# A change to a kernel

A Trainium2 kernel in raw Bass. Each change is traced through the code before it is run; then its result is given, and at the end why.

## The inputs

From the reference program:

~~~python
D_MODEL = 1024
BATCH = 1
SEQ = 256
DEPTH = 2
M_HEADS = 4
M_QK_DIM = 128
M_V_DIM = 256
M_QK_WIDTH = M_HEADS * M_QK_DIM
M_V_WIDTH = M_HEADS * M_V_DIM
M_CHUNK = 64
CONV_K = 4
A_Q_HEADS = 16
A_KV_HEADS = 4
A_HEAD_DIM = 64
A_GROUP = A_Q_HEADS // A_KV_HEADS
A_Q_WIDTH = A_Q_HEADS * A_HEAD_DIM
A_KV_WIDTH = A_KV_HEADS * A_HEAD_DIM
WINDOW = 128
N_BUCKETS = 32
MAX_DISTANCE = 128
D_FF = 4 * D_MODEL
EPS = 1e-6
IN_SIZES = (2 * M_QK_WIDTH, M_V_WIDTH, M_V_WIDTH, M_HEADS, M_HEADS,
            A_Q_WIDTH, A_KV_WIDTH, A_KV_WIDTH, D_MODEL, D_MODEL)
N_IN = sum(IN_SIZES)
DEPTH_2 = 1
HEAD_DIM = 64
N_HEADS_MOBA = 8
N_HEADS_SB = 8
W_MOBA = N_HEADS_MOBA * HEAD_DIM
W_SB = N_HEADS_SB * HEAD_DIM
MOBA_BLOCK = 256
MOBA_TOPK = 3
Q_CHUNK = 128
PEER_HEADS = 8
PEER_NKEYS = 128
PEER_N_EXPERTS = PEER_NKEYS * PEER_NKEYS
PEER_QDIM = 256
PEER_HALF = PEER_QDIM // 2
PEER_TOPK = 16
PEER_TOK_CHUNK = 128
RMS_EPS = 1e-6
IN_WIDTH = sum(IN_SPLITS)
_drawn_inputs = setup_inputs
def setup_inputs(seed=0):
    out = dict(first_inputs(seed))
    for name, value in second_inputs(seed + 1).items():
        if name != "x":
            out[name + "_2"] = value
    return out
def setup_inputs(seed=0):
    import zlib
    import numpy as np
    out = dict(_drawn_inputs(seed))
    spreads = {}
    factors = {'conv_b': 3.53,
     'b_igate': 64.0,
     'attn_sinks': 3.911,
     'norm1_g_2': 3.935,
     'norm2_g_2': 17.102,
     'final_norm_g_2': 27.971}
    for name, (base, spread) in spreads.items():
        noise = np.random.default_rng([zlib.crc32(name.encode()), seed]).standard_normal(out[name].shape)
        drawn = base * np.exp(spread * noise) if base else spread * noise
        out[name] = __import__('jax').numpy.asarray(drawn.astype(out[name].dtype))
    for name, factor in factors.items():
        out[name] = (out[name] * factor).astype(out[name].dtype)
    return out
~~~

## The kernel

This version passes the check below. Parts that the changes do not touch are left out, as marked.

~~~python
from contextlib import ExitStack, contextmanager
import numpy as np
import concourse.bass as bass
from concourse import mybir
F32 = mybir.dt.float32
F32R = mybir.dt.float32r
U32 = mybir.dt.uint32
I32 = mybir.dt.int32
ALU = mybir.AluOpType
ACT = mybir.ActivationFunctionType
X = mybir.AxisListType.X
P = 128
D, SEQ, DEPTH = 1024, 256, 2
TT = SEQ // P
KT = D // P
EPS = 1e-6
NEG = -1.0e30
LOWEST = -3.0e38
M_HEADS, M_DK, M_DV = 4, 128, 256
A_HEADS, A_KV, A_DH = 16, 4, 64
# ... lines 21 to 28 left out
P_HEADS, P_KEYS, P_TOP = 8, 128, 16
HP = 2 * P_HEADS
SLOTS = P_HEADS * P_TOP
# ... lines 32 to 37 left out
ITEMS = TT * SLOTS
# ... lines 39 to 42 left out
def route_after(g):
    first = {1: 3, 2: 14, 3: 24}.get(g, P_TOP * (g - 2) + 4)
# ... lines 45 to 47 left out
def ring_places():
    places = []
    for n in range(ITEMS):
        last = {p: m for m, p in enumerate(places)}
# ... lines 52 to 143 left out
        elif name in t_in:
# ... lines 145 to 147 left out
        elif name in f_of:
# ... lines 149 to 162 left out
        elif name in t_in:
# ... lines 164 to 206 left out
    def mark(self, name, key=0, by=1):
        assert (name, self.scope, key) not in self.where, (name, key)
        self.total[name] = self.total.get(name, 0) + by
        self.where[name, self.scope, key] = self.total[name]
        return by
    def at(self, name, key=0, scope=None):
        return self.known.where[name, self.scope if scope is None else scope, key] if self.known else 1
# ... lines 214 to 220 left out
def build(nc, A, out, known):
    counts = Counts(known)
    ctx = ExitStack()
    at, mark = counts.at, counts.mark
    S = {name: ctx.enter_context(nc.semaphore(name)) for name in SIGNALS}
    with ctx:
# ... lines 227 to 232 left out
        xa_hi, xa_lo, xb_hi, xb_lo = xa[:, 0], xa[:, 1], xb[:, 0], xb[:, 1]
# ... lines 234 to 286 left out
        ak = view("ak", o, 2 * A_KV * SEQ)[:, 0:A_KV * SEQ].rearrange("p (j t) -> p j t", j=A_KV)
# ... lines 288 to 292 left out
        att_banks = ctx.enter_context(nc.psum_tensor("att", [P, 4, 512], F32))
        att = [att_banks[:, b, :] for b in range(4)]
# ... lines 295 to 308 left out
        def area(name, at, size):
            return arena[:, used[name][0] + at:used[name][0] + at + size]
# ... lines 311 to 325 left out
        queries = area("ga", 0, 2 * QUERY_RING * SEQ).rearrange("p (h t) -> p h t", h=2 * QUERY_RING)
        rank = [area(n_, 0, HP * P_KEYS).rearrange("p (h n) -> p h n", h=HP) for n_ in ("qk", "mqk")]
        g_last = area("mv", 0, D)
        expert = area("mv", D, TT * SLOTS).bitcast(U32)
        weight = area("mv", D + TT * SLOTS, TT * SLOTS)
        dots = area("mv", D + 2 * TT * SLOTS, TT * SLOTS)
        iota_i, iota16 = area("ak", 0, P_TOP).bitcast(I32), area("ak", P_TOP, P_TOP)
        top_s = area("ak", 32, 2 * P_TOP).rearrange("p (i k) -> p i k", i=2)
        top_i = area("ak", 64, 2 * P_TOP).bitcast(U32).rearrange("p (i k) -> p i k", i=2)
        top_f = area("ak", 96, 2 * P_TOP).rearrange("p (i k) -> p i k", i=2)
        pos = area("ak", 128, P_TOP).bitcast(U32)
        pos_i = area("ak", 144, 2 * P_TOP).bitcast(U32).rearrange("p (i k) -> p i k", i=2)
        pos_f = area("ak", 176, 2 * P_TOP).rearrange("p (i k) -> p i k", i=2)
        both_f = area("ak", 208, 2 * P_TOP).rearrange("p (i k) -> p i k", i=2)
        expert_f = area("ak", 240, P_TOP)
        cand = area("ak", 256, P_TOP * P_TOP).rearrange("p (a b) -> p a b", a=P_TOP)
# ... lines 342 to 347 stand in the diff
        q0, q1, q2 = SLOT[QUERY0], SLOT[QUERY0 + 1], (QUERY0 + 2) % RING
        def slot_rows(i):
            return [row_over("w_hi", i), row_over("w_lo", i)]
        rows_ring = slot_rows(q2) + [area("mo", 0, ROW), row_over("xa", 0), row_over("xa", 1)]
        rows_ring += [raw[HOME[QUERY0 + h]] for h in range(2, P_HEADS)]
# ... lines 353 to 363 left out
        def sync_program(sp):
# ... lines 365 to 373 left out
            for l in range(DEPTH):
                counts.scope = l
                for u, unit in enumerate(units):
                    if unit == ("mqk", 2, "F"):
                        if l > 0:
                            sp.wait_ge(S["gate_lo"], at("gate_lo", 0, l - 1))
                        sp.dma_start(gate_raw[:], A["gates"][l].rearrange("p (k n) -> p k n", k=KT)).then_inc(
# ... lines 381 to 384 left out
                    elif unit == ("wo", 0, "T"):
                        sp.wait_ge(S["turned"], at("turned", ("hm", KT - 1)))
# ... lines 387 to 402 left out
            for u, unit in enumerate(units2):
                if unit == ("mix", 0, "T"):
                    sp.wait_ge(S["pair_done"], at("pair_done", STEPS[-1]))
                    sp.dma_start(g_peer, rows_of(A["norm2_g_2"])).then_inc(S["g_loaded"], mark("g_loaded", "n2", 16))
                    sp.dma_start(g_last, rows_of(A["final_norm_g_2"].rearrange("(o d) -> o d", o=1))).then_inc(
                        S["g_last_loaded"], mark("g_last_loaded", 0, 16))
                    sp.wait_ge(S["x_lo"], at("x_lo", ("y2", KT - 1)))
# ... lines 410 to 456 left out
        def unit_f(banks, s, xh, xl, key, turned=None, between=lambda: None):
# ... lines 458 to 467 left out
        def unit_wide(banks, s, x2, key, between=lambda: None):
# ... lines 469 to 477 left out
        def unit_y(banks, s, xh, xl, key, turned=None):
            h, lw = whi(s, "F"), wlo(s, "F")
            for b in range(2):
                for n_ in range(2):
                    for k in range(4):
# ... lines 483 to 485 left out
                        m = passes(banks[b][:, n_ * SEQ:(n_ + 1) * SEQ], h[:, kk, n_ * P:(n_ + 1) * P],
                                   lw[:, kk, n_ * P:(n_ + 1) * P], xh[:, kk, :], xl[:, kk, :], k == 0, k == 3)
            m.then_inc(S["unit_done"], mark("unit_done", key))
        def unit_v(banks, s, xh, xl, key):
            h, lw = whi(s, "F"), wlo(s, "F")
            for t in range(TT):
                for k in range(8):
                    tok = slice(t * P, (t + 1) * P)
                    m = passes(banks[0][:, t * 256:(t + 1) * 256], xh[:, k, tok], xl[:, k, tok],
                               h[:, k, :], lw[:, k, :], k == 0, k == 7)
            m.then_inc(S["unit_done"], mark("unit_done", key))
        def half_t(banks, s, xh, xl, t, k0, first, last, ks=range(4)):
            h, lw = whi(s, "T"), wlo(s, "T")
            tok = slice(t * P, (t + 1) * P)
            for k in ks:
# ... lines 501 to 507 stand in the diff
                    if normed:
                        pe.wait_ge(S["x_lo"], at("x_lo", (normed, t, n_)))
                    if in_halves and t == n_ == 0:
                        half_t(b, s, xh, xl, t, k0[n_], first[n_], last[n_], range(2))
# ... lines 512 to 518 stand in the diff
                    if t == 0:
                        m.then_inc(S["tile_done"], mark("tile_done", (tag, n_)))
                    else:
                        m.then_inc(S["unit_done"], mark("unit_done", ("u", u)))
        def unit_t(banks, s, xh, xl, k0, first, last, key, between=lambda: None):
            for t in range(TT):
                if t == 1:
                    between()
                m = half_t(banks, s, xh, xl, t, k0, first, last)
# ... lines 528 to 532 left out
        def norm_act(act, tag, t):
# ... lines 534 to 537 left out
            elif tag == "last":
# ... lines 539 to 543 left out
        def norm_pool(pool, tag, t):
            pool.wait_ge(S["ssq_ready"], at("ssq_ready", (tag, t)))
            nc.gpsimd.tensor_tensor(rstd[:, t:t + 1], ssq[:, t:t + 1], eps_d[:, 0:1], ALU.add).then_inc(
                S["ms_ready"], mark("ms_ready", (tag, t)))
            pool.wait_ge(S["ms_ready"], at("ms_ready", (tag, t)))
            nc.gpsimd.tensor_tensor(rstd[:, t:t + 1], rstd[:, t:t + 1], minus_half[:, 0:1], ALU.pow).then_inc(
                S["rstd_ready"], mark("rstd_ready", (tag, t)))
        def norm_dve(dve, tag, t, g):
            dve.wait_ge(S["rstd_ready"], at("rstd_ready", (tag, t)))
            for b in range(2):
# ... lines 554 to 561 stand in the diff
                if k % 4 == 3:
                    m.then_inc(S["turned"], mark("turned", (tag, t, k // 4)))
        def tile_act(act, dst_hi, tag, t):
            for b in range(2):
                act.wait_ge(S["turned"], at("turned", (tag, t, b)))
                nc.scalar.copy(dst_hi[:, 4 * b:4 * b + 4, t * P:(t + 1) * P], att[2 * t + b][:].rearrange("p (k n) -> p k n", k=4)).then_inc(
                    S["x_hi"], mark("x_hi", (tag, t, b)))
        def tile_dve(dve, dst_hi, dst_lo, tag, t, halves=range(2)):
            for b in halves:
                dve.wait_ge(S["x_hi"], at("x_hi", (tag, t, b)))
                nc.vector.tensor_tensor(dst_lo[:, 4 * b:4 * b + 4, t * P:(t + 1) * P], att[2 * t + b][:].rearrange("p (k n) -> p k n", k=4),
                                        dst_hi[:, 4 * b:4 * b + 4, t * P:(t + 1) * P].bitcast(F32), ALU.subtract).then_inc(
                    S["x_lo"], mark("x_lo", (tag, t, b)))
        def turn_pe(pe, src, tag, ready, kts=KT):
# ... lines 576 to 587 left out
        def turn_dve(dve, dst_hi, dst_lo, tag, scale, kts=KT):
            for k in range(kts):
                dve.wait_ge(S["x_hi"], at("x_hi", (tag, k | 1)))
                ps = att[k // 2][:, (k % 2) * SEQ:(k % 2 + 1) * SEQ]
                nc.vector.scalar_tensor_tensor(dst_lo[:, k, :], ps, scale(k), dst_hi[:, k, :].bitcast(F32),
                                                   ALU.mult, ALU.subtract).then_inc(S["x_lo"], mark("x_lo", (tag, k)))
# ... lines 594 to 634 left out
        def layer_pe(pe, l):
            def step(u, first_time=True):
# ... lines 637 to 648 left out
                xh, xl = (xb_hi, xb_lo) if name in ("bm", "wo", "down") else (xa_hi, xa_lo)
# ... lines 650 to 742 left out
            for u, (name, i, kind) in enumerate(units):
# ... lines 744 to 755 left out
                else:
                    b, s, xh, xl = step(u)
                    j = TURNED_WITHIN.get((name, i))
                    within = {("gb", 3): turn_hm, ("aq", 1): gate_more_columns}.get((name, i), lambda: None)
                    between = within if j is None else (lambda: turn_probs(j))
# ... lines 761 to 793 left out
        def layer_act(act, l):
# ... lines 795 to 853 left out
            def take(name, i):
# ... lines 855 to 872 left out
                elif name == "ba":
                    act.wait_ge(S["y_ready"], at("y_ready", i))
                    nc.scalar.copy(xb_hi[:, 2 * i:2 * i + 2, :], ga[:, 2 * i:2 * i + 2, :]).then_inc(S["y_hi"], mark("y_hi", i))
                elif name == "up":
                    k0 = 4 * (i // 2 % 2) + 2 * (i % 2)
# ... lines 878 to 888 left out
                    nc.scalar.copy(xb_hi[:, k0:k0 + 2, :], sq[:, 2 + i % 2, :].rearrange("p (n t) -> p n t", n=2)).then_inc(
# ... lines 890 to 967 left out
        def layer_dve(dve, l):
# ... lines 969 to 1040 left out
            def hm():
# ... lines 1042 to 1046 left out
                for t in range(TT):
                    for h in range(M_HEADS):
                        piece = mo[:, t, h * M_DV:(h + 1) * M_DV]
                        nc.vector.scalar_tensor_tensor(piece, num[:, t, h, 0:M_DV], n_c[:, 4 * t + h:4 * t + h + 1], piece,
                                                           ALU.mult, ALU.mult).then_inc(S["hm_ready"], mark("hm_ready", (t, h)))
            def logits(j):
# ... lines 1053 to 1060 left out
                for t in range(TT):
# ... lines 1062 to 1072 left out
                    nc.vector.scalar_tensor_tensor(negm[:, 4 * t:4 * t + 4], mx[:, 4 * t:4 * t + 4], -1.0, sink,
                                                   ALU.mult, ALU.min).then_inc(S["negm_ready"], mark("negm_ready", (j, t)))
# ... lines 1075 to 1077 left out
            def normalise(j):
                for t in range(TT):
                    r = rinv[:, 4 * t:4 * t + 4]
                    dve.wait_ge(S["sink_exp"], at("sink_exp", (j, t)))
                    nc.vector.tensor_tensor(r, sums[:, 4 * t:4 * t + 4], esink[:, 4 * t:4 * t + 4], ALU.add).then_inc(
# ... lines 1083 to 1087 left out
                    nc.vector.tensor_tensor(p, p, r.unsqueeze(2).broadcast_to([P, GROUP, width]), ALU.mult).then_inc(
# ... lines 1089 to 1099 left out
            def take(name, i):
                b = BANKS[name, i]
                if name == "ak":
                    unit(name, i)
                    for odd in range(2):
                        ps = b[0][64 * odd:64 * odd + 64, :].rearrange("p (j t) -> p j t", j=2)
                        for half in range(2):
                            last = (odd, half) == (1, 1)
                            nc.vector.tensor_copy(ak[64 * half:64 * half + 64, odd::2, :], ps).then_inc(
# ... lines 1109 to 1114 left out
                elif name in ("ga", "gb"):
# ... lines 1116 to 1118 left out
                    nc.vector.tensor_reduce(tile[:, 2 * i:2 * i + 2, :], both.rearrange("p n (c t) -> p n t c", c=2), X, ALU.add).then_inc(
                        S["emptied_dve"], mark("emptied_dve", (name, i)))
                elif name in ("bm", "ba"):
# ... lines 1122 to 1125 left out
                    nc.vector.tensor_tensor(piece, b[0][:].rearrange("p (n t) -> p n t", n=2), piece, ALU.mult).then_inc(
                        S["emptied_dve"], mark("emptied_dve", (name, i)))
                    if name == "ba":
                        y = ga[:, 2 * i:2 * i + 2, :]
                        dve.wait_ge(S["emptied_dve"], at("emptied_dve", (name, i)))
                        nc.vector.tensor_tensor(y, y, piece, ALU.add).then_inc(S["y_ready"], mark("y_ready", i))
# ... lines 1132 to 1138 left out
                elif name == "up":
                    k0 = 4 * (i // 2 % 2) + 2 * (i % 2)
# ... lines 1141 to 1151 left out
                    else:
                        both = att_banks[:, 2 * (i % 2):2 * (i % 2) + 2, :]
                        nc.vector.tensor_reduce(sq[:, i % 2, :].rearrange("p (n t) -> p n t", n=2),
                                                both.rearrange("p n (c t) -> p n t c", c=2), X, ALU.add).then_inc(
                            S["emptied_dve"], mark("emptied_dve", (name, i)))
                        dve.wait_ge(S["emptied_dve"], at("emptied_dve", (name, i)))
                        nc.vector.scalar_tensor_tensor(sq[:, 2 + i % 2, :], sq[:, i % 2, :], 0.0, sq[:, i % 2, :], ALU.max, ALU.mult).then_inc(
# ... lines 1159 to 1161 left out
            def ff_rest(i):
                k0 = 4 * (i // 2 % 2) + 2 * (i % 2)
                dve.wait_ge(S["ff_hi"], at("ff_hi", i))
                nc.vector.tensor_tensor(xb_lo[:, k0:k0 + 2, :], sq[:, 2 + i % 2, :].rearrange("p (n t) -> p n t", n=2),
                                            xb_hi[:, k0:k0 + 2, :].bitcast(F32), ALU.subtract).then_inc(
                    S["ff_lo"], mark("ff_lo", i))
            def wo_add(half, t):
                piece = x_res[:, t, 512 * half:512 * (half + 1)]
                nc.vector.tensor_tensor(piece, BANKS["wo", 2 * half][t][:], piece, ALU.add).then_inc(
# ... lines 1171 to 1249 left out
        def layer_pool(pool, l):
# ... lines 1251 to 1256 left out
            for k in range(4):
                pool.wait_ge(S["silu_sig"], at("silu_sig", k))
                for kk in (2 * k, 2 * k + 1):
                    nc.gpsimd.tensor_tensor(qk[:, kk, :], qk[:, kk, :], sig[:, kk, :], ALU.mult).then_inc(
# ... lines 1261 to 1271 left out
            nc.gpsimd.tensor_tensor(n_ms, n_rec, n_rec, ALU.mult).then_inc(S["num_norm"], mark("num_norm", 0))
            pool.wait_ge(S["num_norm"], at("num_norm", 0))
            nc.gpsimd.tensor_tensor(n_ms, n_ms, n_ss, ALU.mult).then_inc(S["num_norm"], mark("num_norm", 1))
            pool.wait_ge(S["num_norm"], at("num_norm", 1))
            nc.gpsimd.tensor_tensor(n_ms, n_ms, eps_v, ALU.add).then_inc(S["num_norm"], mark("num_norm", 2))
# ... lines 1277 to 1281 left out
        def start_pool(pool):
# ... lines 1283 to 1295 left out
            nc.gpsimd.tensor_scalar(neg_sink, neg_sink, -1.0, None, ALU.mult).then_inc(
# ... lines 1297 to 1335 left out
        def second_pe(pe):
            def operands(u, first_time=True):
# ... lines 1338 to 1344 left out
                xh, xl = (xb_hi, xb_lo) if name in ("yab", "pq") else (xa_hi, xa_lo)
# ... lines 1346 to 1366 left out
            def product(tag, p):
# ... lines 1368 to 1370 left out
                for e in range(2):
                    h = 2 * p + e
                    v0, v1 = v[:, 0, h * DH2:(h + 1) * DH2], v[:, 1, h * DH2:(h + 1) * DH2]
                    first, second = (att[2 + t][DH2 * e:DH2 * e + DH2, 3 * P:4 * P] for t in range(TT))
# ... lines 1375 to 1384 left out
            def queries_of(t, n_, ks):
                s = SLOT[QUERY0]
                h, lw, tok = whi(s, "F"), wlo(s, "F"), slice(t * P, (t + 1) * P)
                for k in ks:
                    if n_ == 0 and k % 4 == 0:
                        pe.wait_ge(S["x_lo"], at("x_lo", ("n2", t, k // 4)))
                    m = passes(acc[n_ if t == 0 else 0][:, n_ * SEQ + t * P:n_ * SEQ + (t + 1) * P], h[:, k, n_ * P:(n_ + 1) * P],
                               lw[:, k, n_ * P:(n_ + 1) * P], xb_hi[:, k, tok], xb_lo[:, k, tok], k == 0, k == 7)
                if ks[-1] == 7:
                    if (t, n_) == (1, 1):
                        m.then_inc(S["unit_done"], mark("unit_done", ("u", at_unit2["pq", 0])))
                    else:
                        m.then_inc(S["query_done"], mark("query_done", (t, n_)))
            def rank_half(i):
                pe.wait_ge(S["query_in"], at("query_in", i))
                nc.tensor.matmul(att[i][:, i * P:(i + 1) * P], queries[:, i, 0:P], keys[:, i, :],
                                 start=True, stop=True).then_inc(S["rank_done"], mark("rank_done", (0, 0, i)))
            def first_queries():
                pe.wait_ge(S["lo_ready"], QUERY0 + 1)
                emptied2(pe, "mix", 0)
                emptied2(pe, "mix", 1)
# ... lines 1406 to 1421 stand in the diff
                    for i in range(2):
                        m = nc.tensor.matmul(att[2 * t + h % 2][:, i * P:(i + 1) * P], queries[:, 2 * (h % QUERY_RING) + i, t * P:(t + 1) * P],
                                             keys[:, 2 * h + i, :], start=True, stop=True)
                    m.then_inc(S["rank_done"], mark("rank_done", (h, t)))
            def other_queries(h):
                b, s, xh, xl = operands(at_unit2["pq", h])
                unit_f(b, s, xh, xl, ("u", at_unit2["pq", h]))
            def query_piece(h, piece):
                u = at_unit2["pq", h]
                if piece == 0:
                    b, s, xh, xl = operands(u)
                else:
                    b, s, xh, xl = operands(u, False)
                hi, lo = whi(s, "F"), wlo(s, "F")
                n_, k0 = piece // 4, 2 * (piece % 4)
                for k in (k0, k0 + 1):
# ... lines 1438 to 1441 left out
            def row_times_coefficient(n):
                t = n // SLOTS
                first, last = n % SLOTS == 0, n in (SLOTS - 1, ITEMS - 2)
# ... lines 1445 to 1449 left out
                if n == SLOTS:
                    for n_ in range(2):
                        nc.tensor.matmul(row_sums[t][n_][:], ident[:], x_res[:, t, 512 * n_:512 * n_ + 512], start=True, stop=False)
                    first = False
                pe.wait_ge(S["diag_ready"], n + 1)
                m = nc.tensor.matmul(row_sums[t][0][:], diag[n % 4], rows_ring[PLACE[n]][:, D:D + 512], start=first, stop=last)
                if n == ITEMS - 2:
                    m.then_inc(S["half_sum"], mark("half_sum"))
                nc.tensor.matmul(row_sums[t][1][:], diag[n % 4], rows_ring[PLACE[n]][:, D + 512:ROW], start=first,
                                 stop=last).then_inc(S["rows_multiplied"], 1)
            tile_pe(pe, "n1", 0)
            for u, (name, i, kind) in enumerate(units2):
                fresh, late = scored_at(u), scored_at(u - 2)
                if (name, i) in (("va", 1), ("mix", 3)) or name == "pq":
                    continue
                if (name, i) == ("va", 0):
                    by_tile(pe, operands, u, (0, 4), (True, False), (False, True), "va",
                            lambda t: tile_pe(pe, "n1", 1) if t == 0 else None, "n1")
# ... lines 1468 to 1474 stand in the diff
                    if kind == "F":
                        unit_f(b, s, xh, xl, ("u", u), between=between)
                    elif kind == "Y":
                        unit_y(b, s, xh, xl, ("u", u), "y2" if i == 0 else None)
                    else:
                        unit_t(b, s, xh, xl, 4 * (i % 2), i % 2 == 0, i % 2 == 1, ("u", u), between)
# ... lines 1481 to 1498 left out
        def second_act(act):
            def unit(name, i):
                act.wait_ge(S["unit_done"], at("unit_done", ("u", at_unit2[name, i])))
            def weights(tag, p):
                if tag == "m":
                    act.wait_ge(S["pair_negm"], at("pair_negm", p))
                    for e in range(2):
                        for t in range(TT):
                            piece = lg2[:, e, 0:P] if t == 0 else lg2[:, e, P:3 * P]
                            last = (e, t) == (1, 1)
# ... lines 1509 to 1528 left out
            def y_rounded(tag, p):
                n_ = STEPS.index((tag, p))
                act.wait_ge(S["pair_done"], at("pair_done", (tag, p)))
                for t in range(TT):
                    nc.scalar.copy(xb_hi[:, n_, t * P:(t + 1) * P], att[2 + t][:, 3 * P:4 * P]).then_inc(
# ... lines 1534 to 1539 left out
            def first_take(i):
                act.wait_ge(S["query_done"], at("query_done", (0, i)))
                nc.scalar.copy(queries[:, i, 0:P], acc[i][:, i * SEQ:i * SEQ + P]).then_inc(S["query_in"], mark("query_in", i))
            def first_rank(i):
                act.wait_ge(S["rank_done"], at("rank_done", (0, 0, i)))
                nc.scalar.copy(rank[0][:, i, :], att[i][:, i * P:(i + 1) * P]).then_inc(S["rank_ready"], mark("rank_ready", (0, 0, i)))
            def rank_take(h, tiles=range(TT)):
                for t in tiles:
                    act.wait_ge(S["rank_done"], at("rank_done", (h, t)))
# ... lines 1549 to 1556 left out
            def diagonal(n):
# ... lines 1558 to 1560 left out
                if n % P_TOP == 0:
                    act.wait_ge(S["weighted"], n // P_TOP + 1)
# ... lines 1563 to 1618 left out
            for u, (name, i, kind) in enumerate(units2[:at_unit2["pq", 0]]):
# ... lines 1620 to 1630 left out
                    keys_take()
                elif (name, i) == ("mix", 3):
                    norm_act(act, "n2", 0)
                    split_hi(act, at_unit2["pq", 1])
                    tile_act(act, xb_hi, "n2", 0)
# ... lines 1636 to 1643 stand in the diff
            weight_exp(0)
            take("pq", 1)
            rank_take(0, [1])
            rank_take(1)
            split_hi(act, at_unit2["pq", 3])
            nc.scalar.activation(small[:, 120:121], zero_all, ACT.Gelu)
            for n in range(ITEMS):
# ... lines 1651 to 1658 left out
                if n % P_TOP == 10 and n // P_TOP + 1 < ALL_HEADS:
# ... lines 1660 to 1667 left out
            act.wait_ge(S["rstd_ready"], at("rstd_ready", ("last", 1)))
# ... lines 1669 to 1673 left out
        def second_dve(dve):
            def unit(name, i):
                dve.wait_ge(S["unit_done"], at("unit_done", ("u", at_unit2[name, i])))
            def logits(p):
# ... lines 1678 to 1688 left out
                nc.vector.tensor_scalar(negm2, mx2, -1.0, None, ALU.mult).then_inc(S["pair_negm"], mark("pair_negm", p))
            def sticks(p):
                dve.wait_ge(S["odds_masked"], at("odds_masked", (p, 3)))
                for e in range(2):
                    for c0, c1 in ((0, P), (P, 3 * P)):
                        nc.vector.tensor_tensor_scan(left[:, e, c0:c1 - 1][:, ::-1], stay[:, e, c0 + 1:c1][:, ::-1],
                                                         zero_all[:, 0:1].broadcast_to([P, c1 - c0 - 1]), 1.0, ALU.mult, ALU.add).then_inc(
# ... lines 1696 to 1698 left out
                nc.vector.tensor_tensor(lg2[:, :, :], stop[:, :, :], left[:, :, :], ALU.mult).then_inc(
# ... lines 1700 to 1705 left out
            def normalise(p):
# ... lines 1707 to 1709 left out
                for t, (c0, c1) in enumerate(((0, P), (P, 3 * P))):
                    nc.vector.tensor_tensor(lg2[:, :, c0:c1], lg2[:, :, c0:c1],
                                            rinv2[:, 2 * t:2 * t + 2].unsqueeze(2).broadcast_to([P, 2, c1 - c0]), ALU.mult).then_inc(
                        S["pair_scaled"], mark("pair_scaled", (p, t)))
            def y_rest(tag, p):
                n_ = STEPS.index((tag, p))
                dve.wait_ge(S["x_hi"], at("x_hi", ("y2", n_)))
                for t in range(TT):
                    tok = slice(t * P, (t + 1) * P)
                    nc.vector.tensor_tensor(xb_lo[:, n_, tok], att[2 + t][:, 3 * P:4 * P], xb_hi[:, n_, tok].bitcast(F32),
                                            ALU.subtract).then_inc(S["x_lo"], mark("x_lo", ("y2", n_) if t == 1 else ("y2 first", n_)))
            def take(name, i):
                b = BANKS[name, i]
                if name == "yab":
                    unit(name, i)
                    for n_, g in enumerate((ga, gb)):
# ... lines 1726 to 1728 left out
                        nc.vector.tensor_tensor(piece, b[n_][:].rearrange("p (n t) -> p n t", n=2), piece, ALU.mult).then_inc(
# ... lines 1730 to 1732 left out
                    nc.vector.tensor_tensor(y, y, gb[:, 2 * i:2 * i + 2, :], ALU.add).then_inc(S["y_ready"], mark("y_ready", i))
# ... lines 1734 to 1740 left out
            def mix_add(half, t):
                piece = x_res[:, t, 512 * half:512 * (half + 1)]
                nc.vector.tensor_tensor(piece, BANKS["mix", 2 * half][t][:], piece, ALU.add).then_inc(
                    S["emptied_dve"], mark("emptied_dve", ("mix", 2 * half + t)))
            def top_first(t, h, lists):
                for values, val, idx, key in lists:
                    nc.vector.max(val[:, 0:8], values).then_inc(S["routed"], mark("routed", ("top8", (t, h, key))))
                for values, val, idx, key in lists:
                    dve.wait_ge(S["routed"], at("routed", ("top8", (t, h, key))))
                    nc.vector.max_index(idx[:, 0:8], val[:, 0:8], values).then_inc(S["routed"], mark("routed", ("top8_at", (t, h, key))))
                for values, val, idx, key in lists:
                    dve.wait_ge(S["routed"], at("routed", ("top8_at", (t, h, key))))
                    nc.vector.match_replace(values, val[:, 0:8], values, LOWEST).then_inc(
                        S["routed"], mark("routed", ("top8_out", (t, h, key))))
            def top_next(t, h, lists):
                for values, val, idx, key in lists:
                    dve.wait_ge(S["routed"], at("routed", ("top8_out", (t, h, key))))
                    nc.vector.max(val[:, 8:16], values).then_inc(S["routed"], mark("routed", ("next8", (t, h, key))))
                for values, val, idx, key in lists:
# ... lines 1760 to 1774 stand in the diff
                elif part == 1:
                    top_next(t, h, halves)
                    dve.wait_ge(S["routed"], at("routed", ("next8_at", (t, h, 1))))
                    nc.vector.tensor_copy(top_f, top_i).then_inc(S["routed"], mark("routed", ("top_f", (t, h))))
                    nc.vector.tensor_tensor(cand, top_s[:, 0, :].unsqueeze(2).broadcast_to([P, P_TOP, P_TOP]),
                                            top_s[:, 1, :].unsqueeze(1).broadcast_to([P, P_TOP, P_TOP]), ALU.add).then_inc(
                        S["routed"], mark("routed", ("cand", (t, h))))
                elif part == 2:
                    dve.wait_ge(S["routed"], at("routed", ("cand", (t, h))))
                    top_first(t, h, sums)
                    top_next(t, h, sums)
                else:
                    dve.wait_ge(S["routed"], at("routed", ("next8_at", (t, h, 2))))
                    nc.vector.tensor_scalar(pos_i[:, 0, :], pos, 4, None, ALU.logical_shift_right).then_inc(
                        S["routed"], mark("routed", ("pos_i", (t, h, 0))))
                    nc.vector.tensor_scalar(pos_i[:, 1, :], pos, P_TOP - 1, None, ALU.bitwise_and).then_inc(
                        S["routed"], mark("routed", ("pos_i", (t, h, 1))))
                    dve.wait_ge(S["routed"], at("routed", ("pos_i", (t, h, 1))))
                    nc.vector.tensor_copy(pos_f, pos_i).then_inc(S["routed"], mark("routed", ("pos_f", (t, h))))
                    dve.wait_ge(S["routed"], at("routed", ("pos_f", (t, h))))
                    for i in range(2):
                        nc.vector.tensor_tensor(pick[:, i], pos_f[:, i, :].unsqueeze(2).broadcast_to([P, P_TOP, P_TOP]),
                                                iota16.unsqueeze(1).broadcast_to([P, P_TOP, P_TOP]), ALU.is_equal).then_inc(
                            S["routed"], mark("routed", ("pick", (t, h, i))))
                    dve.wait_ge(S["routed"], at("routed", ("pick", (t, h, 1))))
                    for i in range(2):
                        nc.vector.tensor_tensor(pick[:, i], pick[:, i], top_f[:, i, :].unsqueeze(1).broadcast_to([P, P_TOP, P_TOP]),
                                                ALU.mult).then_inc(S["routed"], mark("routed", ("picked", (t, h, i))))
                    dve.wait_ge(S["routed"], at("routed", ("picked", (t, h, 1))))
                    nc.vector.tensor_reduce(both_f, pick, X, ALU.add).then_inc(S["routed"], mark("routed", ("both_f", (t, h))))
                    dve.wait_ge(S["routed"], at("routed", ("both_f", (t, h))))
# ... lines 1806 to 1813 stand in the diff
                nc.vector.tensor_scalar(weight[:, g * P_TOP:(g + 1) * P_TOP], best[:, g, :], best[:, g, 0:1], None,
                                        ALU.subtract).then_inc(S["best_diff"], mark("best_diff", g))
            def head_weights(g):
                dve.wait_ge(S["best_exp"], at("best_exp", g))
                nc.vector.reciprocal(wsum[:, g:g + 1], wsum[:, g:g + 1]).then_inc(S["wrec"], mark("wrec", g))
                dve.wait_ge(S["wrec"], at("wrec", g))
                w = weight[:, g * P_TOP:(g + 1) * P_TOP]
                nc.vector.tensor_scalar(w, w, wsum[:, g:g + 1], None, ALU.mult).then_inc(S["weighted"], 1)
            def row_dot(n):
                row = rows_ring[PLACE[n]][:, 0:D]
                dve.wait_ge(S[f"gathered{PLACE[n]}"], 16 * (USES_BEFORE[n] + 1))
                nc.vector.scalar_tensor_tensor(row, row, 1.0, hn[:, n // SLOTS, :], ALU.mult, ALU.mult,
                                               accum_out=dots[:, n:n + 1]).then_inc(S["rows_used"], 1)
            def v_sum():
                dve.wait_ge(S["rows_multiplied"], SLOTS)
                for n_ in range(2):
                    piece = x_res[:, 0, 512 * n_:512 * (n_ + 1)]
                    nc.vector.tensor_tensor(piece, row_sums[0][n_][:], piece, ALU.add).then_inc(
                        S["x_peer"], mark("x_peer", (0, n_)))
            def last_norm():
                dve.wait_ge(S["g_last_loaded"], at("g_last_loaded"))
                dve.wait_ge(S["rstd_ready"], at("rstd_ready", ("last", 0)))
                nc.vector.scalar_tensor_tensor(x_res[:, 0, :], x_res[:, 0, :], rstd[:, 0:1], g_last, ALU.mult, ALU.mult).then_inc(
                    S["final_ready"], mark("final_ready"))
            def last_tile():
                for n_ in range(2):
# ... lines 1840 to 1846 left out
                    nc.vector.scalar_tensor_tensor(x_res[:, 1, half], row, dots[:, ITEMS - 1:ITEMS], row_sums[1][n_][:], ALU.mult, ALU.add).then_inc(
                        S["x_peer"], mark("x_peer", (1, n_)))
                for n_ in range(2):
                    half = slice(512 * n_, 512 * n_ + 512)
                    dve.wait_ge(S["x_peer"], at("x_peer", (1, n_)))
                    nc.vector.tensor_tensor(junk[:, 0, half], x_res[:, 1, half], g_last[:, half], ALU.mult).then_inc(
                        S["x_scaled"], mark("x_scaled", n_))
                dve.wait_ge(S["ssq_ready"], at("ssq_ready", ("half", 1)))
                nc.vector.scalar_tensor_tensor(rstd[:, 1:2], ssq[:, 0:1], EPS, ssq[:, 1:2], ALU.add, ALU.add).then_inc(
                    S["ms_sum"], mark("ms_sum"))
                dve.wait_ge(S["rstd_ready"], at("rstd_ready", ("last", 1)))
                dve.wait_ge(S["x_scaled"], at("x_scaled", 0))
                nc.vector.tensor_scalar(x_res[:, 1, 0:512], junk[:, 0, 0:512], rstd[:, 1:2], None, ALU.mult).then_inc(
                    S["half_ready"], mark("half_ready"))
            def peer_norm():
                dve.wait_ge(S["tile_done"], at("tile_done", ("mix", 1)))
# ... lines 1863 to 1873 stand in the diff
                nc.vector.scalar_tensor_tensor(x_res[:, t, :], x_res[:, t, :], fin_rstd[:, t:t + 1], g_row, ALU.mult, ALU.mult).then_inc(
                    S["x_fin"], mark("x_fin", t))
            def add_and_gain(half, t):
                mlp_add(dve, DEPTH - 1, half, t)
                dve.wait_ge(S["mlp_added"], at("mlp_added", (half, t), DEPTH - 1))
                cols = slice(512 * half, 512 * half + 512)
                nc.vector.tensor_tensor(hn[:, t, cols], x_res[:, t, cols], g_row[:, cols], ALU.mult).then_inc(
                    S["x_gain"], mark("x_gain", (t, half)))
            def both_norms(t):
                dve.wait_ge(S["rstd_ready"], at("rstd_ready", ("n1", t)))
                for b in range(2):
                    half = slice(512 * b, 512 * b + 512)
                    nc.vector.scalar_tensor_tensor(hn[:, t, half], hn[:, t, half], rstd[:, t:t + 1], g_next[:, half], ALU.mult, ALU.mult).then_inc(
# ... lines 1887 to 1935 left out
        def second_pool(pool):
            for t in range(TT):
                one = slice(t, t + 1)
                pool.wait_ge(S["ssq_ready"], at("ssq_ready", ("fin", t)))
                nc.gpsimd.tensor_tensor(fin_ms[:, one], ssq[:, one], eps_d[:, 0:1], ALU.add).then_inc(S["ms_ready"], mark("ms_ready", ("fin", t)))
                pool.wait_ge(S["ms_ready"], at("ms_ready", ("fin", t)))
                nc.gpsimd.tensor_tensor(fin_eps[:, one], fin_ms[:, one], eps_d[:, 0:1], ALU.mult).then_inc(S["ms_ready"], mark("ms_ready", ("eps", t)))
                pool.wait_ge(S["ssq_ready"], at("ssq_ready", ("n1", t)))
                pool.wait_ge(S["ms_ready"], at("ms_ready", ("eps", t)))
                nc.gpsimd.tensor_tensor(rstd[:, one], gain_ssq[:, one], fin_eps[:, one], ALU.add).then_inc(S["ms_ready"], mark("ms_ready", ("n1", t)))
# ... lines 1946 to 1952 left out
            for t in range(TT):
                dst = dist_i[:, 0:P] if t == 0 else dist_i[:, P:3 * P]
                nc.gpsimd.iota(dst, pattern=[[1, P * (t + 1)]], base=-P * t, channel_multiplier=-1).then_inc(
# ... lines 1956 to 1959 left out
            for h in range(H2):
                nc.gpsimd.tensor_scalar(moba_bias[:, h, :], dist, 2.0 ** (-8.0 * (h + 1) / H2), None, ALU.mult).then_inc(
# ... lines 1962 to 1970 left out
            for p in range(PAIRS):
                pool.wait_ge(S["left_one"], at("left_one", 3 * P - 1))
                pool.wait_ge(S["odds"], at("odds", (p, 1, 1)))
                n_ = 0
                for tile, fill in ((stay, 1.0), (stop, 0.0)):
                    for t in range(TT):
                        d = tile[:, :, 0:P] if t == 0 else tile[:, :, 2 * P:3 * P]
                        nc.gpsimd.affine_select(out=d, in_=d, compare_op=ALU.is_ge, fill=fill, base=-1,
# ... lines 1979 to 1995 stand in the diff
                    pool.wait_ge(S["rows_multiplied"], USER_BEFORE[n] + 1)
                elif 5 <= PLACE[n] < 11:
                    pool.wait_ge(S["lo_ready"], QUERY0 + PLACE[n] - 5 + 2 + 1)
                elif PLACE[n] >= 11:
                    pool.wait_ge(S["unit_done"], at("unit_done", ("u", at_unit2["pq", P_HEADS - 1])))
                nc.gpsimd.indirect_dma_start(
                    rows_ring[PLACE[n]], None, A["peer_uv"], bass.IndirectOffsetOnAxis(ap=expert[:, n:n + 1], axis=0)
                ).then_inc(S[f"gathered{PLACE[n]}"], 16)
                if n == SLOTS + 40:
                    norm_pool(pool, "last", 0)
            pool.wait_ge(S["ms_sum"], at("ms_sum"))
            nc.gpsimd.tensor_tensor(rstd[:, 1:2], rstd[:, 1:2], minus_half[:, 0:1], ALU.pow).then_inc(
                S["rstd_ready"], mark("rstd_ready", ("last", 1)))
# ... lines 2009 to 2064 left out
~~~

## The check

Each version is built for the chip and then run in the instruction-level simulator with its race detector on. The run must end, and the outputs must be finite and agree with the reference within bounds. A version can fail by a data race, a semaphore race, a deadlock, NaN or inf, wrong values, a read of memory that it has not written, or a refusal by the build. The simulator fills memory that was never written with NaN and refuses most reads of bytes that still belong to an earlier tile.

## Change 1, to the kernel above

~~~diff
--- before.py
+++ after.py
@@ -342,6 +342,14 @@
         pick = area("ak", 512, 2 * P_TOP * P_TOP).rearrange("p (i k a) -> p i k a", i=2, k=P_TOP)
         best = area("ak", 1024, TT * SLOTS).rearrange("p (h k) -> p h k", h=ALL_HEADS)
         wsum = area("ak", 1280, ALL_HEADS)
+        f_top = area("ak", 1296, 16).rearrange("p (i k) -> p i k", i=2)
+        f_cand = area("ak", 1312, 64).rearrange("p (a b) -> p a b", a=8)
+        f_best, f_pos = area("ak", 1376, 8), area("ak", 1384, 8).bitcast(U32)
+        f_pos_i = area("ak", 1392, 16).bitcast(U32).rearrange("p (i k) -> p i k", i=2)
+        f_pos_f = area("ak", 1408, 16).rearrange("p (i k) -> p i k", i=2)
+        f_pick = area("ak", 1424, 128).rearrange("p (i k a) -> p i k a", i=2, k=8)
+        f_both = area("ak", 1552, 16).rearrange("p (i k) -> p i k", i=2)
+        f_expert = area("ak", 1568, 8)
         ROW = 2 * D
         def row_over(name, i):
             return nc.alloc_sbuf_tensor_at(f"row_{name}{i}", [P, ROW], F32, offset=offset_of[name] + 4 * ROW * i)[:]
@@ -501,7 +509,8 @@
                 m = passes(banks[t][:], xh[:, k0 + k, tok], xl[:, k0 + k, tok], h[:, k, :], lw[:, k, :],
                            first and k == 0, last and k == 3)
             return m
-        def by_tile(pe, operands, ua, k0, first, last, tag, between=lambda t: None, normed=None, in_halves=False):
+        def by_tile(pe, operands, ua, k0, first, last, tag, between=lambda t: None, normed=None, in_halves=False,
+                    earlier=lambda t: None):
             for t in range(TT):
                 for n_, u in enumerate((ua, ua + 1)):
                     b, s, xh, xl = operands(u, t == 0)
@@ -512,7 +521,10 @@
                         pe.wait_ge(S["lo_ready"], 1)
                         half_t(b, s, xh, xl, t, k0[n_], first[n_], last[n_], range(2, 3))
                     else:
-                        half_t(b, s, xh, xl, t, k0[n_], first[n_], last[n_], range(3))
+                        half_t(b, s, xh, xl, t, k0[n_], first[n_], last[n_], range(2))
+                        if n_ == 1:
+                            earlier(t)
+                        half_t(b, s, xh, xl, t, k0[n_], first[n_], last[n_], range(2, 3))
                     if n_ == 1:
                         between(t)
                     m = half_t(b, s, xh, xl, t, k0[n_], first[n_], last[n_], range(3, 4))
@@ -554,8 +566,8 @@
                 half = slice(512 * b, 512 * b + 512)
                 nc.vector.scalar_tensor_tensor(hn[:, t, half], x_res[:, t, half], rstd[:, t:t + 1], g[:, half], ALU.mult, ALU.mult).then_inc(
                     S["hn_ready"], mark("hn_ready", (tag, t, b)))
-        def tile_pe(pe, tag, t):
-            for k in range(KT):
+        def tile_pe(pe, tag, t, ks=range(KT)):
+            for k in ks:
                 if k % 4 == 0:
                     pe.wait_ge(S["hn_ready"], at("hn_ready", (tag, t, k // 4)))
                 m = nc.tensor.transpose(att[2 * t + k // 4][:, (k % 4) * P:(k % 4 + 1) * P], hn[:, t, k * P:(k + 1) * P], ident[:])
@@ -1406,16 +1418,17 @@
                 queries_of(0, 0, range(8))
                 queries_of(0, 1, range(4))
                 rank_half(0)
-                tile_pe(pe, "n2", 1)
                 queries_of(0, 1, range(4, 8))
-                queries_of(1, 0, range(2))
+                tile_pe(pe, "n2", 1, range(4))
                 rank_half(1)
-                queries_of(1, 0, range(2, 8))
+                tile_pe(pe, "n2", 1, range(4, 8))
+                queries_of(1, 0, range(8))
                 queries_of(1, 1, range(8))
             def rank_keys(h, tiles=range(TT)):
                 emptied2(pe, "pq", h)
                 if h == 1:
                     pe.wait_ge(S["rank_ready"], at("rank_ready", (0, 0, 1)))
+                    pe.wait_ge(S["routed"], at("routed", ("first8_at", 1)))
                 elif h >= 2:
                     pe.wait_ge(S["rank_ready"], at("rank_ready", (h - 2, TT - 1)))
                 for t in tiles:
@@ -1468,7 +1481,7 @@
                 elif (name, i) == ("mix", 2):
                     pe.wait_ge(S["keys_ready"], at("keys_ready", 3))
                     by_tile(pe, operands, u, (0, 4), (True, False), (False, True), "mix",
-                            lambda t: tile_pe(pe, "n2", 0) if t == 1 else None)
+                            earlier=lambda t: tile_pe(pe, "n2", 0) if t == 1 else None)
                 else:
                     b, s, xh, xl = operands(u)
                     between = (lambda: turned(*late)) if late else (lambda: None)
@@ -1636,8 +1649,8 @@
                     norm_act(act, "n2", 1)
             first_take(0)
             first_rank(0)
+            first_take(1)
             tile_act(act, xb_hi, "n2", 1)
-            first_take(1)
             first_rank(1)
             take("pq", 0)
             split_hi(act, at_unit2["pq", 2])
@@ -1760,15 +1773,56 @@
                     dve.wait_ge(S["routed"], at("routed", ("next8", (t, h, key))))
                     nc.vector.max_index(idx[:, 8:16], val[:, 8:16], values).then_inc(
                         S["routed"], mark("routed", ("next8_at", (t, h, key))))
+            def first_experts():
+                for i in range(2):
+                    scores_ = att[i][:, i * P:(i + 1) * P]
+                    dve.wait_ge(S["rank_done"], at("rank_done", (0, 0, i)))
+                    nc.vector.max(top_s[:, i, 0:8], scores_).then_inc(S["routed"], mark("routed", ("first8", i)))
+                    dve.wait_ge(S["routed"], at("routed", ("first8", i)))
+                    nc.vector.max_index(top_i[:, i, 0:8], top_s[:, i, 0:8], scores_).then_inc(S["routed"], mark("routed", ("first8_at", i)))
+                dve.wait_ge(S["routed"], at("routed", ("first8_at", 1)))
+                nc.vector.tensor_copy(f_top, top_i[:, :, 0:8]).then_inc(S["routed"], mark("routed", "f_top"))
+                nc.vector.tensor_tensor(f_cand, top_s[:, 0, 0:8].unsqueeze(2).broadcast_to([P, 8, 8]),
+                                        top_s[:, 1, 0:8].unsqueeze(1).broadcast_to([P, 8, 8]), ALU.add).then_inc(
+                    S["routed"], mark("routed", "f_cand"))
+                dve.wait_ge(S["routed"], at("routed", "f_cand"))
+                sums_ = f_cand.rearrange("p a b -> p (a b)")
+                nc.vector.max(f_best, sums_).then_inc(S["routed"], mark("routed", "f_best"))
+                dve.wait_ge(S["routed"], at("routed", "f_best"))
+                nc.vector.max_index(f_pos, f_best, sums_).then_inc(S["routed"], mark("routed", "f_pos"))
+                dve.wait_ge(S["iota"], at("iota", 1))
+                dve.wait_ge(S["routed"], at("routed", "f_pos"))
+                nc.vector.tensor_scalar(f_pos_i[:, 0, :], f_pos, 3, None, ALU.logical_shift_right).then_inc(
+                    S["routed"], mark("routed", ("f_pos_i", 0)))
+                nc.vector.tensor_scalar(f_pos_i[:, 1, :], f_pos, 7, None, ALU.bitwise_and).then_inc(
+                    S["routed"], mark("routed", ("f_pos_i", 1)))
+                dve.wait_ge(S["routed"], at("routed", ("f_pos_i", 1)))
+                nc.vector.tensor_copy(f_pos_f, f_pos_i).then_inc(S["routed"], mark("routed", "f_pos_f"))
+                dve.wait_ge(S["routed"], at("routed", "f_pos_f"))
+                for i in range(2):
+                    nc.vector.tensor_tensor(f_pick[:, i], f_pos_f[:, i, :].unsqueeze(2).broadcast_to([P, 8, 8]),
+                                            iota16[:, 0:8].unsqueeze(1).broadcast_to([P, 8, 8]), ALU.is_equal).then_inc(
+                        S["routed"], mark("routed", ("f_pick", i)))
+                for i in range(2):
+                    dve.wait_ge(S["routed"], at("routed", ("f_pick", i)))
+                    nc.vector.tensor_tensor(f_pick[:, i], f_pick[:, i], f_top[:, i, :].unsqueeze(1).broadcast_to([P, 8, 8]),
+                                            ALU.mult).then_inc(S["routed"], mark("routed", ("f_picked", i)))
+                dve.wait_ge(S["routed"], at("routed", ("f_picked", 1)))
+                nc.vector.tensor_reduce(f_both, f_pick, X, ALU.add).then_inc(S["routed"], mark("routed", "f_both"))
+                dve.wait_ge(S["routed"], at("routed", "f_both"))
+                nc.vector.scalar_tensor_tensor(f_expert, f_both[:, 0, :], float(P_KEYS), f_both[:, 1, :], ALU.mult, ALU.add).then_inc(
+                    S["routed"], mark("routed", "f_expert"))
+                dve.wait_ge(S["routed"], at("routed", "f_expert"))
+                nc.vector.tensor_copy(expert[:, 0:8], f_expert).then_inc(S["expert_ready"], mark("expert_ready", "first"))
             def route(g, part):
                 t, h = g // P_HEADS, g % P_HEADS
                 halves = [(rank[t][:, 2 * h + i, :], top_s[:, i, :], top_i[:, i, :], i) for i in range(2)]
                 sums = [(cand.rearrange("p a b -> p (a b)"), best[:, g, :], pos, 2)]
                 if part == 0 and g == 0:
-                    dve.wait_ge(S["iota"], at("iota", 1))
-                    for i in range(2):
+                    for values, val, idx, i in halves:
                         dve.wait_ge(S["rank_ready"], at("rank_ready", (0, 0, i)))
-                        top_first(t, h, halves[i:i + 1])
+                        nc.vector.match_replace(values, val[:, 0:8], values, LOWEST).then_inc(
+                            S["routed"], mark("routed", ("top8_out", (t, h, i))))
                 elif part == 0:
                     dve.wait_ge(S["rank_ready"], at("rank_ready", (h, t)))
                     top_first(t, h, halves)
@@ -1806,8 +1860,8 @@
                     nc.vector.scalar_tensor_tensor(expert_f, both_f[:, 0, :], float(P_KEYS), both_f[:, 1, :], ALU.mult, ALU.add).then_inc(
                         S["routed"], mark("routed", ("expert_f", (t, h))))
                     dve.wait_ge(S["routed"], at("routed", ("expert_f", (t, h))))
-                    c = t * SLOTS + h * P_TOP
-                    nc.vector.tensor_copy(expert[:, c:c + P_TOP], expert_f).then_inc(
+                    c, known_ = t * SLOTS + h * P_TOP, 8 if g == 0 else 0
+                    nc.vector.tensor_copy(expert[:, c + known_:c + P_TOP], expert_f[:, known_:P_TOP]).then_inc(
                         S["expert_ready"], mark("expert_ready", (t, h)))
                     diff(g)
             def diff(g):
@@ -1863,11 +1917,11 @@
                 mix_add(1, 0)
                 dve.wait_ge(S["g_loaded"], at("g_loaded", "n2"))
                 norm_dve(dve, "n2", 0, g_peer)
-                tile_dve(dve, xb_hi, xb_lo, "n2", 0, [0])
+                tile_dve(dve, xb_hi, xb_lo, "n2", 0)
                 unit("mix", 3)
                 mix_add(1, 1)
-                tile_dve(dve, xb_hi, xb_lo, "n2", 0, [1])
                 norm_dve(dve, "n2", 1, g_peer)
+                first_experts()
                 tile_dve(dve, xb_hi, xb_lo, "n2", 1)
             def x_fin(t):
                 dve.wait_ge(S["rstd_ready"], at("rstd_ready", ("fin", t)))
@@ -1979,17 +2033,19 @@
                                                     pattern=[[0, 2], [-1, P]], channel_multiplier=1).then_inc(
                             S["odds_masked"], mark("odds_masked", (p, n_)))
                         n_ += 1
-            for t in range(TT):
-                norm_pool(pool, "n2", t)
+            norm_pool(pool, "n2", 0)
             nc.gpsimd.iota(iota_i, pattern=[[1, P_TOP]], base=0, channel_multiplier=0).then_inc(S["iota"], mark("iota", 0))
             pool.wait_ge(S["iota"], at("iota", 0))
             nc.gpsimd.tensor_copy(iota16, iota_i).then_inc(S["iota"], mark("iota", 1))
+            norm_pool(pool, "n2", 1)
             split_lo_by_pool(pool, at_unit2["pq", 1])
             pool.wait_ge(S["hn_ready"], at("hn_ready", ("n2", TT - 1, 1)))
             pool.wait_ge(S["keys_ready"], at("keys_ready", 3))
             pool.wait_ge(S["unit_done"], at("unit_done", ("u", at_unit2["mix", 3])))
             for n in range(ITEMS):
-                if n % P_TOP == 0:
+                if n == 0:
+                    pool.wait_ge(S["expert_ready"], at("expert_ready", "first"))
+                elif n % P_TOP == 0 or n == 8:
                     g = n // P_TOP
                     pool.wait_ge(S["expert_ready"], at("expert_ready", (g // P_HEADS, g % P_HEADS)))
                 if USER_BEFORE[n] is not None:
~~~

### Trace

1. The hunks in order.
 - New views `f_top`…`f_expert` in area "ak", words 1296 to 1576.
 - `by_tile` gains `earlier` and splits `range(3)` into `range(2)` and `range(2, 3)`.
 - `tile_pe` gains `ks`.
 - `first_queries` is reordered: `rank_half`, `tile_pe("n2", 1)`, banks `att[0..3]`, `acc[0..1]`.
 - `rank_keys(1)` gains a wait on `routed`.
 - The "mix" call uses `earlier`.
 - ACT runs `first_take(1)` before `tile_act`.
 - DVE gains `first_experts`, and `route` for g=0 loses its first max and max_index.
 - For g=0 only `expert[:, 8:16]` is written by `route`.
 - `peer_norm` is reordered.
 - Pool moves the iota between the two norms and waits on `expert_ready` "first" at n=0, and on (0,0) at n=8.

2. Space. "ak" is `2 * A_KV * SEQ` = 2048 words. `wsum` is 1280 to 1296. `f_top` 1296–1312, `f_cand` –1376, `f_best` –1384, `f_pos` –1392, `f_pos_i` –1408, `f_pos_f` –1424, `f_pick` –1552, `f_both` –1568, `f_expert` –1576. The new views overlap neither each other nor any printed view. Lines 311 to 325 are left out, so another user of words 1296 and up cannot be excluded there.

3. `by_tile`. For t=0, n_=0 the k order is 0,1 then 2 then 3. `first and k == 0` and `last and k == 3` still hit once each. With `earlier` at t=1, n_=1, transposes into `att[0]`, `att[1]` come between k=1 and k=2. Could the PE wait on itself? `hn_ready ("n2", 0, b)` needs `mix_add(1, 0)`, which needs `tile_done ("mix", 1)`, marked after t=0. No cycle.

4. `peer_norm`. `tile_dve(..., "n2", 0)` now waits for `x_hi ("n2", 0, 1)` ahead of `unit("mix", 3)`. ACT gives that after `turned ("n2", 0, 1)`, and the PE issues it in `earlier`, before mix 3 ends. Nothing there waits for mix 3. The x_lo increments keep their order (0,0), (0,1), so the counts agree.

5. Deadlock in the reordered first queries. PE: `queries_of(0,0)`, half of (0,1), `rank_half(0)` on `query_in` 0, rest of (0,1), four transposes on `hn_ready ("n2",1,0)`, `rank_half(1)` on `query_in` 1, four transposes, then tile 1 on `x_lo ("n2",1,·)`. ACT: take 0, rank 0, take 1, `tile_act`, rank 1. Take 1 needs `query_done (0,1)`, which precedes the tile 1 transposes. `tile_act` half 1 needs the transposes after `rank_half(1)`, whose `query_in` 1 is already given. DVE: `norm_dve ("n2",1)`, then `first_experts` on `rank_done` (0,0,0) and (0,0,1), then `tile_dve` for tile 1. Neither rank half needs tile 1's x_lo. The chain ends.

6. Bank overwrites by PE. `rank_half(0)` writes `att[0]` after `queries_of(0,0,range(8))` waited for x_lo ("n2",0,0) and (0,1), so DVE's reads of `att[0]` and `att[1]` are finished. `queries_of(1, ·)` writes `acc[0]`, read by `first_take(0)`; `rank_half(0)` waited for that. `rank_half(1)` waited for take 1 on `acc[1]`. `att[1]` is next written by `rank_keys(1)`: ACT's read closes by `rank_ready (0,0,1)`, DVE's by the added `first8_at` 1. `rank_keys(2)` on `att[0]` comes later on the PE, behind that same wait. Closed.

7. Reads of the same bank by two engines. After `rank_done (0,0,0)`, `first_rank(0)` on ACT copies `att[0][:, 0:128]` and DVE's `nc.vector.max(top_s[:, i, 0:8], scores_)` reads the same words. No line orders the two. The Trainium skill on PSUM says that two engines on one bank and quadrant collide on silicon, reads included. As memory accesses these are two reads, so no byte has a write in play. For i=1, ACT first does `tile_act`, whose second half waits for transposes after `rank_half(1)`, so overlap is less likely but not excluded. Whether the detector counts a read against a read is not shown by the printed lines: `turn_dve` waits on `(tag, k | 1)`, yet the marks of its ACT partner are left out. This stays open.

8. Values and operands. `max` takes 128 words and 64 words, both at least 8. `max_index` has one PSUM input, which VectorE may read. Are the best 8 of 16×16 sums inside 8×8? A pair with an index of 8 or more in one list has at least eight sums no smaller, so yes, ties aside. `f_pos` is split by shift 3 and mask 7, fitting a row length of 8. ACT's copy of fp32 does not alter scores, so the later full top list agrees in order.

9. Same-engine ordering. VectorE needs a wait for its own read-after-write. `f_top` is marked before `f_cand`, and the product waits on `f_pick`, a later count of the same DVE-only semaphore. `f_pos_i` 1 covers 0. `f_expert` is waited for before the copy. `iota16` is read after `iota` 1. `route` g=0 replaces in `rank[0]` after `rank_ready (0,0,i)`, using `top_s[:, :, 0:8]`, whose max was waited for. `top_i[:, :, 0:8]` remains for `top_f`. The dropped iota wait in `route` is replaced by the one in `first_experts`.

10. Pool. Does the moved iota wait for anything behind it? It only needs norm ("n2", 0), so it cannot block. `expert_ready` becomes 1 for "first", 2 for (0,0). Gathers 0 to 7 read `expert[:, 0:8]`; `route` later writes only 8 to 16, so a pending gather's indices are untouched. At n=8 the wait covers the rest; at n=16 the usual one follows.

11. Earlier gathers into rows. Before, (0,0) held them back; now `first` does. The rows cover `w_hi`/`w_lo` slot q2, `mo` and `xa`. The waits for `hn_ready`, `keys_ready` 3 and `unit_done` of mix 3 remain, and mix reads `xa`. Places 5 to 10 keep `lo_ready`. Units from pq 2 on are assigned slots in omitted lines, so q2's later use is not printed.

12. Weighing. No certain fault follows from the printed lines. The riskiest new access is DVE's read of `att[i]` beside ACT's copy: against later PE writes the added `first8_at` wait closes it, while the read against read rests on how the check treats it. A pass is forecast, with a bank conflict as the chief alternative.

Verdict before the run: it passes the check (chance of passing: 60 in 100).

### Result

The version failed with a data race.

~~~text
PsumBankConflict: PSUM bank conflict (core 0): Activation READ(att) and the earlier DVE READ(att) both use PSUM bank 4, partitions 0-31, and nothing orders them: the earlier instruction is DVE instruction #878 and engine Activation is only synchronized with DVE instructions through #875.
Prior Instruction I-6377 : DVE Max wait:S[rank_done]>=1 out=[dt.float32@arena_set+26696:[[29224, 128], [1, 8]]] in=[dt.float32@att_set:[[2048, 128], [1, 128]]]  update:S[routed]++1
Current Instruction I-2951 : ACT TensorCopy wait:S[rank_done]>=1 out=[dt.float32@arena_set+16424:[[29224, 128], [1, 128]]] in=[dt.float32@att_set:[[2048, 128], [1, 128]]]  update:S[rank_ready]++1
~~~

## Trying a fix

Step 7 found this fault: ACT's copy in `first_rank(0)` and DVE #878, `nc.vector.max`, both read bank 4, `att[0]`, after `rank_done`; ACT knows DVE only through #875. Waiting in `first_experts` for `rank_ready (0,0,i)` orders both halves without holding ACT back.

~~~diff
--- before.py
+++ after.py
@@ -1777,5 +1777,5 @@
                 for i in range(2):
                     scores_ = att[i][:, i * P:(i + 1) * P]
-                    dve.wait_ge(S["rank_done"], at("rank_done", (0, 0, i)))
+                    dve.wait_ge(S["rank_ready"], at("rank_ready", (0, 0, i)))
                     nc.vector.max(top_s[:, i, 0:8], scores_).then_inc(S["routed"], mark("routed", ("first8", i)))
                     dve.wait_ge(S["routed"], at("routed", ("first8", i)))
~~~

DVE's `max` and `max_index` now follow ACT's copy of the same bank, and through it the matmul. For i=1, ACT first needs `tile_act`; its transposes need only `norm_dve`, which DVE runs before `first_experts`, so no cycle arises. `first8_at` still guards `att[1]` against `rank_keys(1)`. No count changes. The remaining risk is a hidden second fault: an omitted user of the "ak" words or of the rows gathered earlier. Chance of passing: 77 in 100.

The patched version passed the check.

The run confirms that the wait on `rank_ready` closes the read-read pair in the check; the patched version was not run on a chip. It cures the fault and gives up the overlap of DVE's search with ACT's copy. For i=1 the search also waits behind `tile_act`, which ACT runs before `first_rank(1)`. Waiting for `first8_at` in `first_rank` was another place, which was not run. The forecast's "need only `norm_dve`" is false: the last four transposes also stand behind `rank_half(1)`, which waits for `query_in` 1. ACT gives that in `first_take(1)`, before `tile_act`, so there is still no cycle.

## Why change 1 failed

The deciding rule, in the message and in the Trainium skill on PSUM alike, is that two engines may not use one bank and quadrant unordered, reads included. Before the change, `route` searched `rank[0]` in SBUF after `rank_ready`.

A chip would be exposed too: the skill page measures ScalarE and VectorE reads that overlap there raising `PSUM_COLLISION` and mostly returning wrong data. No run here shows it on hardware.

The trace in hindsight. Step 7 found the exact pair and stated the skill's rule, then left it open: "As memory accesses these are two reads, so no byte has a write in play." That weighed only conflicting bytes. The check's text does not name a PSUM bank conflict, but the rule that the step cites includes reads against reads. The printed code sufficed to show the pair unordered: `first_rank` and `first_experts` both wait on `rank_done (0, 0, i)`, and no wait joins the copy and the search.

Step 7 also looked for evidence in `turn_dve`, whose left-out partner was not needed. Step 12's "No certain fault follows from the printed lines" is therefore false, and it forecast a pass although a rule already cited spoke against it.

Step 6 closed `att[1]` against later PE writes, which is correct but answers a different question; the patched version keeps that wait, since DVE still reads `att[1]`.

To carry over. When a change makes a second engine read or write a PSUM bank, check that some wait orders it against the engine already reading or writing that bank and quadrant, whichever columns each touches. A shared producer semaphore orders neither reader against the other, and read against read counts.
